# Moving the second layer's adaptive-modulation products from the vector engine to GpSimd, interleaved with the MLP weight splits

A Trainium2 kernel in raw Bass, reviewed for correctness before it was run.

## The reference

~~~python
import math
import jax, jax.numpy as jnp
from jax import lax
import numpy as np
D_MODEL = 1024
BATCH = 1
SEQ = 1024
DEPTH = 2
DEC_BATCH = 1
DEC_SEQ = 32
PAST_LEN = 256
CHUNK = 64
QBLOCK = 128
HEAD_DIM = 64
N_RET = 6
N_FOX = 6
N_DIFF = 6
DIFF_QK = HEAD_DIM // 2
RET_W = N_RET * HEAD_DIM
FOX_W = N_FOX * HEAD_DIM
DIFF_W = N_DIFF * HEAD_DIM
MIX_W = RET_W + FOX_W + DIFF_W
IN_W = 4 * RET_W + 3 * FOX_W + N_FOX + 3 * DIFF_W
D_FF = 4 * D_MODEL
ROPE_THETA = 10000.0
EPS = 1e-6
FORGET_BIAS = 3.0
kernel_name = 'hybrid_streaming_encoder_step'
def _split_points():
    sizes = [RET_W] * 4 + [FOX_W] * 3 + [N_FOX] + [DIFF_W] * 3
    return [int(s) for s in np.cumsum(sizes)[:-1]]
def _rmsnorm(x, g):
    xf = x.astype(jnp.float32)
    y = xf * lax.rsqrt(jnp.mean(xf * xf, axis=-1, keepdims=True) + EPS)
    return (y * g.astype(jnp.float32)).astype(x.dtype)
def _group_norm(x, g, b):
    B, L = x.shape[0], x.shape[1]
    xf = x.astype(jnp.float32)
    mu = jnp.mean(xf, axis=-1, keepdims=True)
    xc = xf - mu
    y = (xc * lax.rsqrt(jnp.mean(xc * xc, axis=-1, keepdims=True) + EPS)).reshape(B, L, -1)
    return (y * g.astype(jnp.float32) + b.astype(jnp.float32)).astype(x.dtype)
def _head_rmsnorm(x, g):
    B, L = x.shape[0], x.shape[1]
    xf = x.astype(jnp.float32)
    y = (xf * lax.rsqrt(jnp.mean(xf * xf, axis=-1, keepdims=True) + EPS)).reshape(B, L, -1)
    return (y * g.astype(jnp.float32)).astype(x.dtype)
def _rope(x, pos):
    half = x.shape[-1] // 2
    inv = ROPE_THETA ** (-jnp.arange(half, dtype=jnp.float32) / half)
    ang = pos.astype(jnp.float32)[:, None] * inv[None, :]
    shp = (1, x.shape[1]) + (1,) * (x.ndim - 3) + (half,)
    cos = jnp.cos(ang).reshape(shp)
    sin = jnp.sin(ang).reshape(shp)
    xf = x.astype(jnp.float32)
    x1, x2 = xf[..., :half], xf[..., half:]
    return jnp.concatenate([x1 * cos - x2 * sin, x1 * sin + x2 * cos], axis=-1).astype(x.dtype)
def _retention(q, k, v, s0):
    B, L, H, dk = q.shape
    C = min(CHUNK, L)
    n = L // C
    log_g = jnp.log1p(-jnp.exp2(-5.0 - jnp.arange(H, dtype=jnp.float32)))
    qc = q.astype(jnp.float32).reshape(B, n, C, H, dk)
    kc = k.astype(jnp.float32).reshape(B, n, C, H, dk) * (dk ** -0.5)
    vc = v.astype(jnp.float32).reshape(B, n, C, H, -1)
    idx = jnp.arange(C, dtype=jnp.float32)
    intra_decay = jnp.exp(log_g[:, None, None] * jnp.abs(idx[:, None] - idx[None, :]))
    scores = jnp.einsum('bnihd,bnjhd->bnhij', qc, kc) * intra_decay
    intra = jnp.einsum('bnhij,bnjhe->bnihe', scores, vc)
    k_w = jnp.exp((C - 1.0 - idx)[:, None] * log_g[None, :])
    u = jnp.einsum('bnjhd,bnjhe->nbhde', kc * k_w[:, :, None], vc)
    chunk_decay = jnp.exp(C * log_g)[:, None, None]
    def step(s, u_c):
        return chunk_decay * s + u_c, s
    s_last, s_before = lax.scan(step, s0.astype(jnp.float32), u)
    q_w = jnp.exp((idx + 1.0)[:, None] * log_g[None, :])
    cross = jnp.einsum('bnihd,nbhde->bnihe', qc * q_w[:, :, None], s_before)
    out = (intra + cross).reshape(B, L, H, -1)
    return out.astype(q.dtype), s_last
def _fox_attention(q, k, v, fq, fk, q_pos, k_pos):
    B, Lq, H, d = q.shape
    qb_len = min(QBLOCK, Lq)
    nb = Lq // qb_len
    scale = d ** -0.5
    q_blocks = q.reshape(B, nb, qb_len, H, d).transpose(1, 0, 2, 3, 4)
    f_blocks = fq.reshape(B, nb, qb_len, H).transpose(1, 0, 2, 3)
    p_blocks = q_pos.reshape(nb, qb_len)
    fk_t = jnp.transpose(fk, (0, 2, 1))[:, :, None, :]
    def block(args):
        qq, fqq, pq = args
        s = jnp.einsum('bqhd,bkhd->bhqk', qq, k, preferred_element_type=jnp.float32) * scale
        s = s + jnp.transpose(fqq, (0, 2, 1))[:, :, :, None] - fk_t
        mask = k_pos[None, :] <= pq[:, None]
        p = jax.nn.softmax(jnp.where(mask, s, -jnp.inf), axis=-1)
        return jnp.einsum('bhqk,bkhd->bqhd', p.astype(v.dtype), v)
    out = lax.map(block, (q_blocks, f_blocks, p_blocks))
    return out.transpose(1, 0, 2, 3, 4).reshape(B, Lq, H, d)
def _diff_attention(q, k, v, lam, q_pos, k_pos):
    B, Lq, H, _, dq = q.shape
    qb_len = min(QBLOCK, Lq)
    nb = Lq // qb_len
    scale = dq ** -0.5
    q_blocks = q.reshape(B, nb, qb_len, H, 2, dq).transpose(1, 0, 2, 3, 4, 5)
    p_blocks = q_pos.reshape(nb, qb_len)
    k_chunk = k_pos // CHUNK
    def block(args):
        qq, pq = args
        s = jnp.einsum('bqhcd,bkhcd->cbhqk', qq, k, preferred_element_type=jnp.float32) * scale
        mask = k_chunk[None, :] <= (pq // CHUNK)[:, None]
        p = jax.nn.softmax(jnp.where(mask, s, -jnp.inf), axis=-1)
        a = p[0] - lam * p[1]
        return jnp.einsum('bhqk,bkhd->bqhd', a.astype(v.dtype), v)
    out = lax.map(block, (q_blocks, p_blocks))
    return out.transpose(1, 0, 2, 3, 4).reshape(B, Lq, H, -1)
def _token_mixers(h, pos, k_pos, past, lam_init, w_in, b_forget, ret_norm_g, ret_norm_b,
                  lam_q1, lam_k1, lam_q2, lam_k2, diff_norm_g):
    B, L, _ = h.shape
    proj = h @ w_in
    rq, rk, rv, rg, fq, fk, fv, ff, dq, dk, dv = jnp.split(proj, _split_points(), axis=-1)
    rq = _rope(rq.reshape(B, L, N_RET, HEAD_DIM), pos)
    rk = _rope(rk.reshape(B, L, N_RET, HEAD_DIM), pos)
    rv = rv.reshape(B, L, N_RET, HEAD_DIM)
    fq = fq.reshape(B, L, N_FOX, HEAD_DIM)
    fk = fk.reshape(B, L, N_FOX, HEAD_DIM)
    fv = fv.reshape(B, L, N_FOX, HEAD_DIM)
    logf = jax.nn.log_sigmoid(ff.astype(jnp.float32) + b_forget.astype(jnp.float32))
    dq = _rope(dq.reshape(B, L, N_DIFF, 2, DIFF_QK), pos)
    dk = _rope(dk.reshape(B, L, N_DIFF, 2, DIFF_QK), pos).reshape(B, L, N_DIFF, HEAD_DIM)
    dv = dv.reshape(B, L, N_DIFF, HEAD_DIM)
    if past is None:
        s0 = jnp.zeros((B, N_RET, HEAD_DIM, HEAD_DIM), jnp.float32)
        fk_all, fv_all, logf_all, dk_all, dv_all = fk, fv, logf, dk, dv
    else:
        pfk, pfv, plogf, pdk, pdv, s0 = past
        fk_all = jnp.concatenate([pfk.astype(fk.dtype), fk], axis=1)
        fv_all = jnp.concatenate([pfv.astype(fv.dtype), fv], axis=1)
        logf_all = jnp.concatenate([plogf.astype(jnp.float32), logf], axis=1)
        dk_all = jnp.concatenate([pdk.astype(dk.dtype), dk], axis=1)
        dv_all = jnp.concatenate([pdv.astype(dv.dtype), dv], axis=1)
    r_out, s_new = _retention(rq, rk, rv, s0)
    r_out = jax.nn.silu(rg) * _group_norm(r_out, ret_norm_g, ret_norm_b)
    f_cum = jnp.cumsum(logf_all, axis=1)
    f_out = _fox_attention(fq, fk_all, fv_all, f_cum[:, -L:], f_cum, pos, k_pos)
    lq1, lk1 = lam_q1.astype(jnp.float32), lam_k1.astype(jnp.float32)
    lq2, lk2 = lam_q2.astype(jnp.float32), lam_k2.astype(jnp.float32)
    lam = jnp.exp(jnp.sum(lq1 * lk1)) - jnp.exp(jnp.sum(lq2 * lk2)) + lam_init
    d_out = _diff_attention(dq, dk_all.reshape(B, -1, N_DIFF, 2, DIFF_QK), dv_all, lam, pos, k_pos)
    d_out = _head_rmsnorm(d_out, diff_norm_g) * (1.0 - lam_init)
    mix = jnp.concatenate([r_out, f_out.reshape(B, L, FOX_W), d_out.astype(r_out.dtype)], axis=-1)
    return mix, (fk, fv, logf, dk, dv, s_new)
def _trunk_layer(x, c, pos, k_pos, past, lam_init, norm1_g, norm2_g, w_ada, b_ada, w_in, b_forget,
                 ret_norm_g, ret_norm_b, lam_q1, lam_k1, lam_q2, lam_k2, diff_norm_g, w_out, w_up, w_down):
    mod = jax.nn.silu(c) @ w_ada + b_ada
    sh1, sc1, g1, sh2, sc2, g2 = jnp.split(mod[:, None, :], 6, axis=-1)
    h = _rmsnorm(x, norm1_g) * (1.0 + sc1) + sh1
    mix, new_state = _token_mixers(h, pos, k_pos, past, lam_init, w_in, b_forget, ret_norm_g, ret_norm_b,
                                   lam_q1, lam_k1, lam_q2, lam_k2, diff_norm_g)
    x = x + g1 * (mix @ w_out)
    h = _rmsnorm(x, norm2_g) * (1.0 + sc2) + sh2
    x = x + g2 * (jnp.square(jax.nn.relu(h @ w_up)) @ w_down)
    return x, new_state
def setup_inputs(seed: int = 0) -> dict:
    key = jax.random.key(seed)
    ks = jax.random.split(key, 32)
    f32 = jnp.float32
    def nrm(k, shape, scale):
        return jax.random.normal(k, shape, f32) * scale
    return {
        'x_prompt': nrm(ks[0], (BATCH, SEQ, D_MODEL), 1.0),
        'x_sample': nrm(ks[1], (DEC_BATCH, DEC_SEQ, D_MODEL), 1.0),
        'cache_fox_k': nrm(ks[2], (DEPTH, DEC_BATCH, PAST_LEN, N_FOX, HEAD_DIM), 1.0),
        'cache_fox_v': nrm(ks[3], (DEPTH, DEC_BATCH, PAST_LEN, N_FOX, HEAD_DIM), 1.0),
        'cache_fox_logf': jax.nn.log_sigmoid(nrm(ks[4], (DEPTH, DEC_BATCH, PAST_LEN, N_FOX), 1.0) + FORGET_BIAS),
        'cache_diff_k': nrm(ks[5], (DEPTH, DEC_BATCH, PAST_LEN, N_DIFF, HEAD_DIM), 1.0),
        'cache_diff_v': nrm(ks[6], (DEPTH, DEC_BATCH, PAST_LEN, N_DIFF, HEAD_DIM), 1.0),
        'state_ret': nrm(ks[7], (DEPTH, DEC_BATCH, N_RET, HEAD_DIM, HEAD_DIM), 0.5),
        'c_prompt': nrm(ks[8], (BATCH, D_MODEL), 1.0),
        'c_sample': nrm(ks[9], (DEC_BATCH, D_MODEL), 1.0),
        'norm1_g': 1.0 + nrm(ks[10], (DEPTH, D_MODEL), 0.05),
        'norm2_g': 1.0 + nrm(ks[11], (DEPTH, D_MODEL), 0.05),
        'w_ada': nrm(ks[12], (DEPTH, D_MODEL, 6 * D_MODEL), D_MODEL ** -0.5),
        'b_ada': nrm(ks[13], (DEPTH, 6 * D_MODEL), 0.02),
        'w_in': nrm(ks[14], (DEPTH, D_MODEL, IN_W), D_MODEL ** -0.5),
        'b_forget': FORGET_BIAS + nrm(ks[15], (DEPTH, N_FOX), 0.1),
        'ret_norm_g': 1.0 + nrm(ks[16], (DEPTH, RET_W), 0.05),
        'ret_norm_b': nrm(ks[17], (DEPTH, RET_W), 0.02),
        'lam_q1': nrm(ks[18], (DEPTH, DIFF_QK), 0.1),
        'lam_k1': nrm(ks[19], (DEPTH, DIFF_QK), 0.1),
        'lam_q2': nrm(ks[20], (DEPTH, DIFF_QK), 0.1),
        'lam_k2': nrm(ks[21], (DEPTH, DIFF_QK), 0.1),
        'diff_norm_g': 1.0 + nrm(ks[22], (DEPTH, DIFF_W), 0.05),
        'w_out': nrm(ks[23], (DEPTH, MIX_W, D_MODEL), MIX_W ** -0.5),
        'w_up': nrm(ks[24], (DEPTH, D_MODEL, D_FF), D_MODEL ** -0.5),
        'w_down': nrm(ks[25], (DEPTH, D_FF, D_MODEL), D_FF ** -0.5),
        'final_g': 1.0 + nrm(ks[26], (D_MODEL,), 0.05),
    }
def reference(x_prompt, x_sample, cache_fox_k, cache_fox_v, cache_fox_logf, cache_diff_k, cache_diff_v,
              state_ret, c_prompt, c_sample, norm1_g, norm2_g, w_ada, b_ada, w_in, b_forget,
              ret_norm_g, ret_norm_b, lam_q1, lam_k1, lam_q2, lam_k2, diff_norm_g, w_out, w_up, w_down,
              final_g):
    lp = x_prompt.shape[1]
    ls = x_sample.shape[1]
    past_len = cache_fox_k.shape[2]
    p_pos = jnp.arange(lp, dtype=jnp.int32)
    s_pos = past_len + jnp.arange(ls, dtype=jnp.int32)
    s_kpos = jnp.arange(past_len + ls, dtype=jnp.int32)
    xp, xs = x_prompt, x_sample
    p_new, s_new = [], []
    for li in range(DEPTH):
        lam_init = 0.8 - 0.6 * math.exp(-0.3 * li)
        layer_w = (norm1_g[li], norm2_g[li], w_ada[li], b_ada[li], w_in[li], b_forget[li],
                   ret_norm_g[li], ret_norm_b[li], lam_q1[li], lam_k1[li], lam_q2[li], lam_k2[li],
                   diff_norm_g[li], w_out[li], w_up[li], w_down[li])
        xp, ps = _trunk_layer(xp, c_prompt, p_pos, p_pos, None, lam_init, *layer_w)
        past = (cache_fox_k[li], cache_fox_v[li], cache_fox_logf[li], cache_diff_k[li], cache_diff_v[li],
                state_ret[li])
        xs, ss = _trunk_layer(xs, c_sample, s_pos, s_kpos, past, lam_init, *layer_w)
        p_new.append(ps)
        s_new.append(ss)
    y_prompt = _rmsnorm(xp, final_g)
    y_sample = _rmsnorm(xs, final_g)
    p_fox_k = jnp.stack([s[0] for s in p_new])
    p_fox_v = jnp.stack([s[1] for s in p_new])
    p_fox_logf = jnp.stack([s[2] for s in p_new])
    p_diff_k = jnp.stack([s[3] for s in p_new])
    p_diff_v = jnp.stack([s[4] for s in p_new])
    p_ret_state = jnp.stack([s[5] for s in p_new])
    s_fox_k = jnp.stack([s[0] for s in s_new])
    s_fox_v = jnp.stack([s[1] for s in s_new])
    s_fox_logf = jnp.stack([s[2] for s in s_new])
    s_diff_k = jnp.stack([s[3] for s in s_new])
    s_diff_v = jnp.stack([s[4] for s in s_new])
    s_ret_state = jnp.stack([s[5] for s in s_new])
    return (y_prompt, y_sample, p_fox_k, p_fox_v, p_fox_logf, p_diff_k, p_diff_v, p_ret_state,
            s_fox_k, s_fox_v, s_fox_logf, s_diff_k, s_diff_v, s_ret_state)
_drawn_inputs = setup_inputs
def setup_inputs(seed=0):
    import zlib
    import numpy as np
    out = dict(_drawn_inputs(seed))
    spreads = {}
    factors = {'cache_fox_logf': 12.008,
     'ret_norm_g': 3.54,
     'ret_norm_b': 8.0,
     'lam_q1': 3.147,
     'lam_q2': 2.898,
     'lam_k2': 5.83,
     'diff_norm_g': 2.706}
    for name, (base, spread) in spreads.items():
        noise = np.random.default_rng([zlib.crc32(name.encode()), seed]).standard_normal(out[name].shape)
        drawn = base * np.exp(spread * noise) if base else spread * noise
        out[name] = __import__('jax').numpy.asarray(drawn.astype(out[name].dtype))
    for name, factor in factors.items():
        out[name] = (out[name] * factor).astype(out[name].dtype)
    return out
~~~

## The kernel before

This version passed the check below.

Parts that the change does not touch are left out, as marked.

~~~python
import numpy as np
import concourse.bass as bass
import concourse.mybir as mybir
D, FF, L = 1024, 4096, 2
TP, TS, PAST, CHUNK = 1024, 32, 256, 64
T = TP + TS
KB = D // 128
HD, PAIRS = 64, 3
GW = 352
GROUPS = T // GW
QT = 9
NKEY = T + PAST
UNIT = 1024
UNITS = [4, 3, 3]
OUT_UNITS = 4
MLP_CHUNKS, FB = 8, 4
PAIR_BASE = [0, 16, 29]
OUT_BASE = [12, 25, 38]
MLP_BASE = 42
NU = MLP_BASE + 8 * MLP_CHUNKS
ADA_CHUNKS, ADA_W, ADA_SLOTS = 8, 768, 4
EXP_AND_LN, LN_FINE = 6, 5
SQS = 6
EPS = 1e-6
NEG = -1e30
PHASES = 11
PRIME = 3
# ... lines 28 to 43 left out
PRODUCTS = key_products()
NP = len(PRODUCTS)
BLOCK_END = [i for i, p in enumerate(PRODUCTS) if p[8]]
COMPONENTS = [0, 2, 4]
ROW_STEPS = [0, 1, 2, 3, 4, "turn 0", 5, 6, 7, 8, "turn 1"]
STEPS = [[], ["gates 0", "gates 1", "gates 2"] + ROW_STEPS, ROW_STEPS]
GATE_COLUMNS = [(0, 512), (512, 512), (1024, NKEY - 1024)]
EARLY_AT = [[], [1, 2, 3, 5, 6, 7, 8], [5, 6, 7, 8]]
TURNED_TILES = [range(0, 4), range(4, 9)]
STEP_AT = [3, 4, 5, 6, 7, 8, 9, 10, 11, 12]
STORES = [0, 4, 4]
PROJ_BANK = [6, 0, 0]
MS_BANK = [6, 4, 7]
GATE_BANK = [6, 7, 3]
EARLY = [0, 1, 2]
Q_CHUNKS = [(0, 384), (384, 768), (768, T)]
K_CHUNKS = [(0, 384), (384, 768), (768, NKEY)]
# ... lines 61 to 79 left out
def build(nc, I, O):
    F32, F32R, BF = mybir.dt.float32, mybir.dt.float32r, mybir.dt.bfloat16
    ALU, ACT, AX = mybir.AluOpType, mybir.ActivationFunctionType, mybir.AxisListType
# ... lines 83 to 95 left out
    h_lo = sb("h_lo", [128, KB * T], F32R)
    w_hi = sb("w_hi", [128, 3, UNIT], F32R)
    w_lo = sb("w_lo", [128, 3, UNIT], F32R)
    raw = sb("raw", [128, 2, UNIT])
    ident = sb("ident", [128, 128])
    mean_of = sb("mean_of", [128, 128])
# ... lines 102 to 111 left out
    consts = sb("consts", [128, 4])
    cond = sb("cond", [128, KB, 2])
    cond_e = sb("cond_e", [128, KB, 2])
    mod_of = [sb(f"mod{li}", [128, 48, 2]) for li in range(L)]
# ... lines 116 to 139 left out
    sq_b, mlp_end = at("sq_b", [128, 2, GW], F32, e)
    ada_w, e = at("ada_w", [128, ADA_SLOTS, ADA_W], F32, mlp_end)
    ada_acc, _ = at("ada_acc", [128, 2, 2, ADA_W], F32, e)
    sq, e = at("sq", [128, SQS, GW], F32, region_b)
    tn, e = at("tn", [128, 2, GW], F32, e)
# ... lines 145 to 147 left out
    qT, e = at("qT", [128, T], F32, e)
    v_tok, e = at("v_tok", [128, 11, 3, HD], F32, e)
    pT, _ = at("pT", [128, 2, 512], F32, e)
    qk_tok, e = at("qk_tok", [128, 2, 256], F32, e)
    rope_tmp, e = at("rope_tmp", [128, 512], F32, e)
    own = e
    o_tok, e = at("o_tok", [128, QT, 128], F32, own)
    gate, e = at("gate", [128, T], F32, e)
    states, e = at("states", [128, 19, HD], F32, e)
    s_mix, e = at("s_mix", [128, 2, 128], F32, e)
    decay, e = at("decay", [128, 2, 128], F32, e)
    sq_r, _ = at("sq_r", [128, QT * 128], F32, e)
    stack_k, stack_q = [None, None], [None, None]
    e = own
    for z in range(2):
        stack_k[z], e = at(f"stack_k{z}", [128, NKEY], F32R, e)
        stack_q[z], e = at(f"stack_q{z}", [128, T], F32R, e)
    cum_bf, _ = at("cum_bf", [128, NKEY], BF, e)
    v_flat = v_tok[:].rearrange("p t y d -> p t (y d)")
    fz, e = at("fz", [6, T], F32, region_b)
    fe, e = at("fe", [6, T], F32, e)
    cum, e = at("cum", [6, NKEY], F32, e)
    cum_mid, e = at("cum_mid", [6, NKEY], BF, e)
    tri, e = at("tri", [128, 128 + 512], F32, e)
    lf_tok, e = at("lf_tok", [128, 11, 6], F32, e)
    wf_raw, e = at("wf_raw", [128, 176], F32, e)
    wf_hi, e = at("wf_hi", [128, 176], F32R, e)
    wf_lo, e = at("wf_lo", [128, 176], F32R, e)
    assert e <= own + 2 * 4 * (NKEY + T)
    ps = nc.alloc_psum_tensor("ps", [128, 8, 512], F32)
    psf = ps[:].rearrange("p b c -> p (b c)")
    def S(name):
        return nc.alloc_semaphore(name)
    passed, const_in, x_in, layer_in, act_self, dve_self, pool_hi = S("passed"), S("const_in"), S("x_in"), S("layer_in"), S("act_self"), S("dve_self"), S("pool_hi")
    act_done, dve_done = S("act_done"), S("dve_done")
    ada_in = [S(f"ada_in{i}") for i in range(ADA_SLOTS)]
    raw_in = [S("raw_in0"), S("raw_in1")]
    raw_used, w_ready, w_used = S("raw_used"), S("w_ready"), S("w_used")
    cond_exp, cond_ready = S("cond_exp"), S("cond_ready")
    ada_done, mod_ps, mod_kept, scaled_in = S("ada_done"), S("mod_ps"), S("mod_kept"), S("scaled_in")
    lam_dot, lam_exp = S("lam_dot"), S("lam_exp")
    sq_ready, sq_ready_dve, sq_used, rb_ready, tn_ready, hi_ready, lo_ready = [
        S(n) for n in ("sq_ready", "sq_ready_dve", "sq_used", "rb_ready", "tn_ready", "hi_ready", "lo_ready")]
    up_ps, up_relu, up_hi, up_lo, down_ps, down_kept, sq_kept = [
        S(n) for n in ("up_ps", "up_relu", "up_hi", "up_lo", "down_ps", "down_kept", "sq_kept")]
    out_ps, out_kept = S("out_ps"), S("out_kept")
    y_ready, y_out = S("y_ready"), S("y_out")
    f_ps, f_exp, f_ln, f_z, f_log, f_turned, f_tok, f_cum, f_rows, f_wsplit, f_in, f_cache, f_out = [
        S(n) for n in ("f_ps", "f_exp", "f_ln", "f_z", "f_log", "f_turned", "f_tok", "f_cum", "f_rows", "f_wsplit", "f_in",
                       "f_cache", "f_out")]
    M = []
    for m in range(3):
        names = ["proj", "qk_kept", "v_kept", "turned", "qkT_kept", "o_ps", "o_kept", "stat", "rstd", "normed",
                 "mix_turned", "mix_hi_kept", "mix_lo_kept", "kv_out", "cache_k", "cache_v"]
        names += [["u_ps", "state_kept", "s_ps", "s_kept", "gate_ps", "gate_exp", "gate_kept", "y_pre", "y_gated",
                   "decay_in", "state_in", "state_out"],
                  ["step", "step_used", "k_high", "q_high", "copies", "low", "parts", "st", "exped", "pv", "inverse",
                   "blocked", "framed"],
                  ["step", "step_used", "k_high", "q_high", "copies", "low", "parts", "st", "exped", "pv", "inverse",
                   "blocked", "framed", "at_zero", "fixed", "squared", "ms", "rstd_kept", "scaled"]][m]
        M.append({n: S(f"m{m}_{n}") for n in names})
    def head_of(m, a):
        return a if m == 1 else a // 2
    CONSTS = [(ident[:], "c_ident"), (mean_of[:], "c_mean"), (ident_bf[:], "c_ident_bf"), (mask_bf[:], "c_mask"),
              (sel[:], "c_sel"), (head_mean[:], "c_head_mean"), (rope_r[:], "c_rope_r"), (rope_d[:], "c_rope_d"), (kw_t[:], "c_kw"), (qw_t[:], "c_qw"),
              (cd_t[:], "c_cd"), (consts[:], "c_consts"), (final_g[:], "final_g"), (cond[:], "c")]
    LAYER = [[(ada_bias[:, li], "b_ada"), (norm_g[:, li], "norm_g"), (vec[:, li], "vec"), (bias_f[:, li:li + 1], "b_forget"),
              (lam_v[:, li], "lam"), (lam_c[:, li], "c_lam")] for li in range(L)]
    def settle(e):
        e.sem_inc(passed, 1)
    def from_layer(name, li):
        src = I[name][ds(li, 1)]
        dims = "abcdef"[:len(src.shape) - 1]
        return src.rearrange(f"o {' '.join(dims)} -> (o {dims[0]}) {' '.join(dims[1:])}")
    def pair_ap(a, n):
        src = a[ds(n, 1)]
        dims = "abcdef"[:len(src.shape) - 1]
        return src.rearrange(f"o {' '.join(dims)} -> (o {dims[0]}) {' '.join(dims[1:])}")
    def begin(e, li, p):
        e.wait_ge(act_done, li * PHASES + (p + PRIME))
        e.wait_ge(dve_done, li * PHASES + (p + PRIME))
    PASSES = [(w_hi, 0), (w_lo, 0), (w_hi, 1)]
    with nc.Block() as block:
        @block.sync
        def _(sp):
            def ada_load(li, f, u):
                g = (li * ADA_CHUNKS + f) * KB + u
                sp.wait_ge(ada_done, 2 * g + 2)
                sp.dma_start(ada_w[:, u % ADA_SLOTS, :], I["w_ada"][ds(g, 1)].rearrange(
                    "o p c -> (o p) c")).then_inc(ada_in[u % ADA_SLOTS], 16)
            def raw_load(u, s):
                sp.wait_ge(raw_used, u + (PRIME - 2))
                sp.dma_start(raw[:, s, :], I["w"][ds(u, 1)].rearrange("o p c -> (o p) c")).then_inc(raw_in[s], 16)
            for f in range(ADA_CHUNKS):
                for u in range(KB):
                    ada_load(0, f, u)
            for li in range(L):
                settle(sp)
                with sp.Fori(0, MLP_BASE // 2) as r:
                    for s in range(2):
                        raw_load(li * NU + r * 2 + s, s)
                settle(sp)
                with sp.Fori(0, MLP_CHUNKS) as f:
                    for u in range(8):
                        raw_load(f * 8 + (li * NU + MLP_BASE + u), u % 2)
                    if li + 1 < L:
                        sp.wait_ge(act_done, li * PHASES + (PRIME + 9))
                        sp.wait_ge(dve_done, li * PHASES + (PRIME + 9))
                        for u in range(KB):
                            ada_load(li + 1, f, u)
        @block.gpsimd
        def _(pool):
            pool.sem_inc(raw_used, PRIME - 1)
            def split(li, u, uc, slot, width, used):
                pool.wait_ge(raw_in[uc % 2], (li * (NU // 2) + (u - uc % 2) // 2 + 1 if isinstance(u, int) else u) * 16)
                pool.wait_ge(w_used, used)
                settle(pool)
                pool.tensor_copy(w_hi[:, slot, 0:width], raw[:, uc % 2, 0:width]).then_inc(pool_hi, 1)
                pool.wait_ge(pool_hi, 1)
                pool.sem_clear(pool_hi)
                pool.tensor_tensor(w_lo[:, slot, 0:width], raw[:, uc % 2, 0:width], w_hi[:, slot, 0:width].bitcast(F32),
                                   ALU.subtract).then_inc(w_ready, 1)
                pool.wait_ge(w_ready, li * NU + u + 1 if isinstance(u, int) else used_after[0])
                pool.sem_inc(raw_used, 1)
            def repeat(n, a):
                s = M[2]
                for c in range(3):
                    if c == 0:
                        pool.wait_ge(s["qkT_kept"], n * 9 + 9)
                        pool.wait_ge(s["cache_k"], (n + 1) * 16)
                        pool.wait_ge(s["st"], n * (4 * NP) + (a - 1) * NP)
                    row_k, row_q = {2: (32, 0), 3: (64, 32)}[a]
                    (k0, k1), (q0, q1) = K_CHUNKS[c], Q_CHUNKS[c]
                    settle(pool)
                    pool.tensor_copy(stack_k[a % 2][row_k:row_k + 32, k0:k1],
                                     kT[32 * a:32 * a + 32, k0:k1]).then_inc(pool_hi, 1)
                    pool.wait_ge(pool_hi, 1)
                    pool.sem_clear(pool_hi)
                    pool.tensor_copy(stack_q[a % 2][row_q:row_q + 32, q0:q1],
                                     qT[32 * a:32 * a + 32, q0:q1]).then_inc(s["copies"], 1)
                    pool.wait_ge(s["copies"], n * 12 + split_count(2, a, c))
            used_after = [None]
            for li in range(L):
                slots = []
                for m in range(3):
                    slots += [2, 0, 1, 1][:UNITS[m]] * PAIRS + [0, 1] * (OUT_UNITS // 2)
                for u, slot in enumerate(slots):
                    before = [v for v in range(u) if slots[v] == slot]
                    last = before[-1] + 1 if before else 0
                    split(li, u, u, slot, UNIT, li * NU + (last + 1))
                    if u >= PAIR_BASE[2] and u < OUT_BASE[2] and (u - PAIR_BASE[2]) % 3 == 2:
                        for a in (2, 3):
                            repeat(li * PAIRS + (u - PAIR_BASE[2]) // 3, a)
                settle(pool)
                with pool.Fori(0, 4 * MLP_CHUNKS) as r:
                    for s in range(2):
                        used_after[0] = li * NU + r * 2 + (MLP_BASE + s + 1)
                        split(li, li * (NU // 2) + r + (MLP_BASE // 2 + 1), s, s, UNIT,
                              li * NU + r * 2 + (MLP_BASE + s - 1 + 1))
        @block.tensor
        def _(pe):
            mm = nc.tensor.matmul
            turn = nc.tensor.transpose
            pe.sem_inc(w_used, 1)
            pe.sem_inc(sq_used, SQS)
            pe.wait_ge(const_in, 16 * len(CONSTS))
            pe.wait_ge(cond_ready, 1)
            def ada_sum(li, f, buf):
                g = li * ADA_CHUNKS + f
                pe.wait_ge(ada_done, g * (2 * KB) + (2 * KB + 2 * ADA_SLOTS))
                pe.wait_ge(mod_kept, g + 1)
                settle(pe)
                for b in range(ADA_W // 128):
                    for q in range(2):
                        last = mm(ps[:, 7, 2 * b + q:2 * b + q + 1], ada_acc[:, buf, q, b * 128:(b + 1) * 128], consts[:, 1:2],
                                  start=True, stop=True)
                last.then_inc(mod_ps, 1)
            def norm(li, c):
                for g in range(GROUPS):
                    for k in range(KB):
                        if g == 0 and k % 2:
                            pe.wait_ge(sq_ready_dve, c * 4 + (k // 2 + 1))
                        else:
                            pe.wait_ge(sq_ready, c * 20 + (k // 2 + 1 if g == 0 else g * KB + k - 3))
                        mm(ps[:, g, 0:GW], mean_of[:], sq[:, (g * KB + k) % SQS, :], start=(k == 0),
                           stop=(k == KB - 1)).then_inc(sq_used, 1)
            def pairs(m, li):
                s = M[m]
                if m:
                    begin(pe, li, [2, 5, 7][m])
                settle(pe)
                with pe.Fori(0, PAIRS) as j:
                    n = li * PAIRS + j
                    ub = li * NU + j * UNITS[m] + PAIR_BASE[m]
                    def turn_qk(t):
                        r, bank = rows(t), 4 + t % 2
                        if t == 0 and m == 0:
                            pe.wait_ge(s["mix_hi_kept"], n * 3 + 1)
# ... lines 346 to 449 left out
            def step(m, s, n, a, k):
                NC, NS = COMPONENTS[m], len(STEPS[m])
# ... lines 452 to 494 left out
            def attention(m, s, n):
                NC, NS = COMPONENTS[m], len(STEPS[m])
# ... lines 497 to 551 left out
            def out_proj(m, li):
                begin(pe, li, [3, 6, 8][m])
                c = li * 3 + m
                settle(pe)
                with pe.Fori(0, 2) as r:
                    for s in range(2):
                        pe.wait_ge(w_ready, li * NU + r * 2 + (OUT_BASE[m] + s + 1))
                        for o in range(2):
                            for g in range(GROUPS):
# ... lines 561 to 669 left out
        def _(act):
            own_ = Chain(act, act_self)
            A = nc.scalar.activation
# ... lines 673 to 688 left out
            act.wait_ge(const_in, 16 * len(CONSTS))
            A(cond_e[:], cond[:], ACT.Exp, scale=-1.0, bias=zero).then_inc(cond_exp, 1)
            def done():
                own_.restart(settle)
# ... lines 693 to 815 left out
            def high(m, s, n, a, c, part):
                NC = COMPONENTS[m]
# ... lines 818 to 842 left out
            def attention(m, s, n, j):
                NC = COMPONENTS[m]
# ... lines 845 to 851 left out
                def inverse(a, qb):
# ... lines 853 to 860 left out
                    if qb == 0:
                        split = a + 1 if m == 1 or a % 2 else a + 2
                        act.wait_ge(s["low"], n * (NC * 3) + 3 * split)
                        act.wait_ge(s["copies"], n * (NC * 3) + 3 * split)
                        if m == 2 and a == 2:
                            act.wait_ge(s["at_zero"], n * 3 + 3)
# ... lines 867 to 977 left out
        def _(dve):
# ... lines 979 to 991 left out
            link(v.reciprocal(cond_e[:], cond_e[:]))
            v.tensor_tensor(cond[:], cond[:], cond_e[:], ALU.mult).then_inc(cond_ready, 1)
            own_.restart(settle)
            def done():
                own_.restart(settle)
                settle(dve)
                dve.drain().then_inc(dve_done, 1)
            def ada_unit(li, f, u, buf):
                g = li * ADA_CHUNKS + f
                dve.wait_ge(ada_in[u % ADA_SLOTS], (g * (KB // ADA_SLOTS) + (u // ADA_SLOTS + 1)) * 16)
                for q in range(2):
                    w, acc = ada_w[:, u % ADA_SLOTS, :], ada_acc[:, buf, q, :]
                    if u:
                        dve.wait_ge(ada_done, g * (2 * KB) + (2 * (u - 1) + q + 1 + 2 * ADA_SLOTS))
                        v.scalar_tensor_tensor(acc, w, cond[:, u, q:q + 1], acc, ALU.mult, ALU.add).then_inc(ada_done, 1)
                    else:
                        v.tensor_scalar(acc, w, cond[:, u, q:q + 1], None, ALU.mult).then_inc(ada_done, 1)
            def ada_kept(li, f):
                n = ADA_W // 128
                dve.wait_ge(mod_ps, li * ADA_CHUNKS + f + 1)
                settle(dve)
                v.tensor_tensor(mod_of[li][:, f * n:(f + 1) * n, :] if isinstance(f, int) else mod_of[li][:, ds(f * n, n), :],
                                ps[:, 7, 0:2 * n].rearrange("p (b s) -> p b s", b=n),
                                (ada_bias[:, li, f * n:(f + 1) * n] if isinstance(f, int) else ada_bias[:, li, ds(f * n, n)])
                                .unsqueeze(2).to_broadcast([128, n, 2]), ALU.add).then_inc(mod_kept, 1)
            def lambdas():
                for li in range(L):
                    for i in range(2):
                        v.tensor_tensor_reduce(lam_p[:], lam_v[:, li, 2 * i, :], lam_v[:, li, 2 * i + 1, :], 1.0, 0.0, ALU.mult,
                                               ALU.add, lam_s[:, li, i:i + 1]).then_inc(lam_dot, 1)
                        dve.wait_ge(lam_dot, li * 2 + (i + 1))
                    own_.mark(v.tensor_scalar(vec[:, li, 2, :], vec[:, li, 2, :], lam_c[:, li, 1:2], None, ALU.mult))
# ... lines 1024 to 1027 left out
            def ada(li):
                begin(dve, li, 0)
                if li == 0:
                    dve.wait_ge(layer_in, L * 16 * len(LAYER[0]))
                    lambdas()
                    for f in range(ADA_CHUNKS):
                        for u in range(KB):
                            if f >= 2 and u == 0:
                                dve.wait_ge(mod_ps, f - 1)
                            ada_unit(0, f, u, f % 2)
                            if u == 2 and f:
                                ada_kept(0, f - 1)
                    ada_kept(0, ADA_CHUNKS - 1)
                dve.wait_ge(mod_kept, (li + 1) * ADA_CHUNKS + 1)
                for w in range(2):
                    own_.mark(v.scalar_tensor_tensor(scale_in[:, li, w, :, :], mod_of[li][:, 24 * w + 8:24 * w + 16, :], 1.0,
# ... lines 1044 to 1046 left out
            def square(c, k):
                dve.wait_ge(sq_used, c * 24 + (k + 1))
                v.tensor_tensor(sq[:, k % SQS, :], x[:, k * T:k * T + GW], x[:, k * T:k * T + GW],
                                ALU.mult).then_inc(sq_ready_dve, 1)
            def norm(li, c, which, p):
                begin(dve, li, p)
# ... lines 1053 to 1081 left out
            def rotate(m, t, bank):
# ... lines 1083 to 1086 left out
                G = 256 // (2 * half)
# ... lines 1088 to 1093 left out
                sin = tab[0:r, t, 1, :].unsqueeze(1).to_broadcast([r, G, half])
                own_.mark(v.tensor_tensor(both[:, :, 0, :], src[:, :, 0, :], cos, ALU.mult))
                own_.mark(v.tensor_tensor(both[:, :, 1, :], src[:, :, 1, :], cos, ALU.mult))
                own_.mark(v.tensor_tensor(t2, src[:, :, 1, :], sin, ALU.mult))
                link(v.tensor_tensor(t1, src[:, :, 0, :], sin, ALU.mult))
                own_.mark(v.tensor_tensor(dst[:, :, 0, :], both[:, :, 0, :], t2, ALU.subtract))
                return v.tensor_tensor(dst[:, :, 1, :], both[:, :, 1, :], t1, ALU.add)
            def pairs(m, li):
                s = M[m]
# ... lines 1103 to 1109 left out
                settle(dve)
                with dve.Fori(0, PAIRS) as j:
                    n = li * PAIRS + j
                    if m == 1:
# ... lines 1114 to 1116 left out
                    for t in range(QT):
# ... lines 1118 to 1124 left out
                        else:
# ... lines 1126 to 1132 left out
                            else:
                                link(last)
                                for h in range(2):
                                    last = v.tensor_scalar(o_tok[0:r, t, 64 * h:64 * h + 64],
                                                           qk_tok[0:r, t % 2, 128 + 64 * h:192 + 64 * h],
                                                           kw_t[0:r, t // 8, ds(j * 2 + h, 1)], None, ALU.mult)
                                last.then_inc(s["qk_kept"], 1)
                        for k, at_ in enumerate(EARLY_AT[m]):
# ... lines 1141 to 1149 left out
            def retention(s, n, j):
# ... lines 1151 to 1154 left out
                own_.mark(v.scalar_tensor_tensor(states[:, 18, :], states[:, 17, :], cd_t[:, 1, ds(j, 1)], ps[:, 2, 0:64],
                                                 ALU.mult, ALU.add))
                for c in range(16):
                    last = v.scalar_tensor_tensor(states[:, c + 1, :], states[:, c, :], cd_t[:, 0, ds(j, 1)],
                                                  ps[:, c % 2, 64 * (c // 2):64 * (c // 2) + 64], ALU.mult, ALU.add)
                    if c < 15:
                        link(last)
                last.then_inc(s["state_kept"], 1)
                for g in range(GROUPS):
                    z = gate[:, g * GW:(g + 1) * GW]
                    dve.wait_ge(s["gate_exp"], n * 3 + (g + 1))
                    v.tensor_tensor(z, z, ps[:, GATE_BANK[g], 0:GW], ALU.mult).then_inc(s["gate_kept"], 1)
                def decayed(i):
                    t, h = divmod(i, 2)
# ... lines 1169 to 1172 left out
                    v.tensor_tensor(s_mix[0:r, i % 2, 0:r], ps[0:r, 4 + i % 2, 0:r], decay[0:r, h, 0:r],
                                    ALU.mult).then_inc(s["s_kept"], 1)
                decayed(0)
                for i in range(18):
# ... lines 1177 to 1181 left out
                    v.tensor_scalar(o_tok[0:r, t, 64 * h:64 * h + 64], ps[0:r, 6 + i % 2, 0:64],
                                    qw_t[0:r, ds(j * 2 + h, 1)], None, ALU.mult).then_inc(s["o_kept"], 1)
            def low(m, s, n, a, c):
                NC = COMPONENTS[m]
# ... lines 1186 to 1199 left out
            def step(m, s, n, a, k):
                NC, NS = COMPONENTS[m], len(STEPS[m])
# ... lines 1202 to 1227 left out
            def attention(m, s, n, j, li):
                NC, NS = COMPONENTS[m], len(STEPS[m])
                def block(a, qb):
# ... lines 1231 to 1234 left out
                    dve.wait_ge(s["inverse"], n * (NC * 3) + (o + 1))
                    last = v.tensor_tensor(dst, ps[64 * h:64 * h + 64, 6 + o % 2, 0:w], dst, ALU.mult)
                    if m == 2 and a % 2:
                        link(last)
                        last = v.scalar_tensor_tensor(y, dst, lam_n[64 * h:64 * h + 64, li:li + 1], y, ALU.mult, ALU.add)
                    last.then_inc(s["blocked"], 1)
                for a in range(EARLY[m]):
# ... lines 1242 to 1256 left out
            def post(m, s, n, j, li):
                if m == 0:
                    dve.wait_ge(s["o_kept"], n * 18 + 18)
                    o = o_tok[:].rearrange("p t (h d) -> p (t h) d", h=2)
                    sqs = sq_r[:].rearrange("p (a d) -> p a d", d=64)
                    link(v.tensor_reduce(st3[:], o, AX.X, ALU.add))
                    link(v.tensor_scalar(st3[:], st3[:], 1.0 / HD, None, ALU.mult))
                    link(v.tensor_tensor(o, o, st3[:].unsqueeze(2).to_broadcast([128, 18, 64]), ALU.subtract))
                    link(v.tensor_tensor(sqs, o, o, ALU.mult))
                    v.tensor_reduce(st1[:], sqs, AX.X, ALU.add).then_inc(s["stat"], 1)
                    dve.wait_ge(s["rstd"], n + 1)
                    v.tensor_tensor(o, o, st2[:].unsqueeze(2).to_broadcast([128, 18, 64]), ALU.mult).then_inc(s["normed"], 1)
                    for i, (bank, c0, w) in enumerate(((4, 0, 512), (5, 512, 512), (3, 1024, 32))):
                        y = sq_r[:, c0:c0 + w]
                        dve.wait_ge(s["y_pre"], n * 3 + (i + 1))
                        if i == 0:
                            dve.wait_ge(s["gate_kept"], n * 3 + 3)
                        v.tensor_tensor(y, y, gate[:, c0:c0 + w], ALU.mult).then_inc(s["y_gated"], 1)
                        dve.wait_ge(s["mix_hi_kept"], n * 3 + (i + 2))
                        v.tensor_tensor(mix_lo[:, ds(j * T + c0, w)], y, mix_hi[:, ds(j * T + c0, w)].bitcast(F32),
                                        ALU.subtract).then_inc(s["mix_lo_kept"], 1)
                    return
                for g in range(GROUPS):
                    z = qT[:, g * GW:(g + 1) * GW]
                    if m == 2:
                        dve.wait_ge(s["rstd_kept"], n * 3 + (g + 2))
                        v.scalar_tensor_tensor(z, z, vec[:, li, 2, ds(j, 1)], kT[:, g * GW:(g + 1) * GW], ALU.mult,
                                               ALU.mult).then_inc(s["scaled"], 1)
                    dve.wait_ge(s["mix_hi_kept"], n * 3 + (g + 2))
                    v.tensor_tensor(mix_lo[:, ds(j * T + g * GW, GW)], z, mix_hi[:, ds(j * T + g * GW, GW)].bitcast(F32),
                                    ALU.subtract).then_inc(s["mix_lo_kept"], 1)
            def residual(i, o, g, gain, out_sem):
                for a, b, q in segments(g):
                    xs = x[:, o + a:o + b] if isinstance(o, int) else x[:, ds(o + a, b - a)]
                    gs = gain(q)
                    last = v.scalar_tensor_tensor(xs, ps[:, i % 6, a - g * GW:b - g * GW], gs, xs, ALU.mult, ALU.add)
                last.then_inc(out_sem, 1)
            def out_proj(m, li):
                begin(dve, li, [3, 6, 8][m])
                c = li * 3 + m
                settle(dve)
                with dve.Fori(0, 2) as r:
                    for i in range(12):
                        dve.wait_ge(out_ps, c * 24 + r * 12 + (i + 1))
# ... lines 1301 to 1303 left out
            def forget(li):
# ... lines 1305 to 1310 left out
                for g in range(GROUPS):
                    last = own_.mark(v.tensor_scalar(fz[:, g * GW:(g + 1) * GW], ps[0:6, g, 0:GW], bias_f[:, li:li + 1], None, ALU.add))
                own_.wait(last)
                v.scalar_tensor_tensor(fe[:], fz[:], -1.0, fz[:], ALU.mult, ALU.max).then_inc(f_z, 1)
                dve.wait_ge(f_z, li + 1)
                link(v.tensor_scalar(fz[:], fz[:], 0.0, None, ALU.min))
                dve.wait_ge(f_ln, li + 1)
                v.tensor_tensor(fz[:], fz[:], fe[:], ALU.subtract).then_inc(f_log, 1)
                dve.wait_ge(f_turned, li + 1)
                for t in range(QT):
                    r = rows(t)
                    last = v.tensor_copy(lf_tok[0:r, t, :], ps[0:r, 3, 8 * t:8 * t + 6])
                last.then_inc(f_tok, 1)
                dve.wait_ge(f_cum, li + 1)
                own_.mark(v.tensor_copy(cum[:, 0:TP], psf[0:6, 4 * 512:4 * 512 + TP]))
                own_.mark(v.tensor_copy(cum[:, TP:T], ps[0:6, 6, PAST:PAST + TS]))
                link(v.tensor_copy(cum[:, T:NKEY], ps[0:6, 6, 0:PAST]))
                link(v.tensor_copy(cum_bf[0:6, :], cum[:]))
                link(v.tensor_tensor(cum[:], cum[:], cum_bf[0:6, :], ALU.subtract))
                own_.mark(v.tensor_copy(cum_bf[32:38, :], cum[:]))
                link(v.tensor_copy(cum_mid[:], cum[:]))
                link(v.tensor_tensor(cum_bf[64:70, :], cum[:], cum_mid[:], ALU.subtract))
                done()
            def mlp(li):
                begin(dve, li, 10)
                settle(dve)
                with dve.Fori(0, MLP_CHUNKS) as f:
                    n = li * MLP_CHUNKS + f
                    for b in range(FB):
                        for g in range(GROUPS):
                            i = b * 3 + g
                            dve.wait_ge(up_relu, n * 12 + (i + 1))
                            v.tensor_tensor(sq_b[:, i % 2, :], relu_b[:, i % 2, :], relu_b[:, i % 2, :],
                                            ALU.mult).then_inc(sq_kept, 1)
                            dve.wait_ge(sq_kept, n * 12 + (i + 1))
                            dve.wait_ge(up_hi, n * 12 + (i + 1))
                            c0 = b * T + g * GW
                            v.tensor_tensor(act_lo[:, c0:c0 + GW], sq_b[:, i % 2, :], act_hi[:, c0:c0 + GW].bitcast(F32),
                                            ALU.subtract).then_inc(up_lo, 1)
                    dve.wait_ge(up_lo, n * 12 + 13)
                    for i in range(24):
                        dve.wait_ge(down_ps, n * 24 + (i + 1))
                        b, g = divmod(i, 3)
                        residual(i, b * T, g, lambda q: mod_of[li][:, 40 + b, q:q + 1], down_kept)
                        if li + 1 < L and i % 2 == 0 and i < 2 * KB:
                            if i == 0:
                                dve.wait_ge(mod_ps, (li + 1) * ADA_CHUNKS + f)
                            ada_unit(li + 1, f, i // 2, 0)
                    dve.wait_ge(down_kept, n * 24 + 30)
                    if li + 1 < L:
                        ada_kept(li + 1, f)
                done()
            for li in range(L):
                ada(li)
                norm(li, li * 2, 0, 1)
                pairs(0, li)
                out_proj(0, li)
                forget(li)
                pairs(1, li)
                out_proj(1, li)
                pairs(2, li)
                out_proj(2, li)
                norm(li, li * 2 + 1, 1, 9)
                mlp(li)
            dve.wait_ge(act_done, L * PHASES + PRIME)
            for k in range(1, KB, 2):
                square(2 * L, k)
            for g in range(GROUPS):
                dve.wait_ge(rb_ready, 2 * L * 3 + g + 1)
                for k in range(KB):
                    xs = x[:, k * T + g * GW:k * T + (g + 1) * GW]
                    v.scalar_tensor_tensor(xs, xs, final_g[:, k:k + 1], rb[:, g % 2, :], ALU.mult, ALU.mult).then_inc(
                        y_ready, 1)
def tables():
    f = np.float32
    pos = np.concatenate([np.arange(TP), PAST + np.arange(TS), np.zeros(96)]).astype(f)
    def rope(half):
        inv = f(10000.0) ** (-np.arange(half, dtype=f) / f(half))
        ang = pos[:, None] * inv[None, :]
        both = np.stack([np.cos(ang), np.sin(ang)], 1).astype(f)
        return np.ascontiguousarray(both.reshape(QT, 128, 2, half).transpose(1, 0, 2, 3))
    g = 1.0 - 2.0 ** (-5.0 - np.arange(6, dtype=np.float64))
    p = np.arange(128)
    kw = np.zeros((128, 2, 6))
    kw[:, 0] = g[None] ** (CHUNK - 1.0 - (p % CHUNK))[:, None] * HD ** -0.5
    kw[:, 1] = g[None] ** (TS - 1.0 - (p % TS))[:, None] * HD ** -0.5
    qw = g[None] ** (p % CHUNK + 1.0)[:, None]
# ... lines 1398 to 1409 left out
    consts = np.tile(np.array([[EPS, 1.0, 0.0, 0.0]]), (128, 1))
    consts[64:67, 3], consts[96:98, 3] = -1.0, 1.0
    lam = np.array([0.8 - 0.6 * np.exp(-0.3 * li) for li in range(L)])
    c_lam = np.tile(np.stack([lam, 1.0 - lam], 1)[:, None, :], (1, 128, 1))
# ... lines 1414 to 1420 left out
def laid_out(i):
# ... lines 1422 to 1432 left out
    a["c"] = c(cc.reshape(2, KB, 128).transpose(2, 1, 0))
    ada = i["w_ada"].reshape(L, KB, 128, ADA_CHUNKS, ADA_W).transpose(0, 3, 1, 2, 4)
    a["w_ada"] = c(ada.reshape(L * ADA_CHUNKS * KB, 128, ADA_W))
    w = unit(i["w_in"][:, :, :4 * 384 + 3 * 384], 128)
    wd = unit(i["w_in"][:, :, 7 * 384 + 6:], 128)
# ... lines 1438 to 1441 left out
    order += [wd[:, [6 + j, j, 3 + j]] for j in range(3)] + [outs[2]]
    up = unit(i["w_up"], 128).reshape(L, MLP_CHUNKS, 4, 128, UNIT)
    down = i["w_down"].reshape(L * MLP_CHUNKS, FB, 128, 4, 256).transpose(0, 3, 2, 1, 4)
    down = down.reshape(L, MLP_CHUNKS, 4, 128, UNIT)
    order += [np.concatenate([up, down], 2).reshape(L, 8 * MLP_CHUNKS, 128, UNIT)]
    a["w"] = c(np.concatenate(order, 1).reshape(L * NU, 128, UNIT))
    wf = i["w_in"][:, :, 7 * 384:7 * 384 + 6].reshape(L, KB, 128, 6).transpose(0, 2, 1, 3).reshape(L, 128, 48)
    a["w_forget"] = c(np.concatenate([wf, np.zeros((L, 128, 128), np.float32)], 2))
# ... lines 1450 to 1464 left out
OUTPUTS = {"y": (128, KB, T), "k0": (L * 3, 128, T), "k1": (L * 3, 128, T), "v_p0": (L * 3, 128, 8, 128),
           "v_p1": (L * 3, 128, 8, 128), "v_s0": (L * 3, TS, 128), "v_s1": (L * 3, TS, 128), "logf": (L, 6, T),
           "state_p": (L * 3, 128, HD), "state_s": (L * 3, 128, HD)}
def kernel(**inputs):
    import concourse.bacc as bacc
    from concourse.bass_utils import run_bass_kernel_spmd
    nc = bacc.Bacc("TRN2", target_bir_lowering=False, num_devices=1)
    arrays = {**laid_out(inputs), **tables()}
    I = {n: nc.dram_tensor(f"in_{n}", a.shape, mybir.dt.from_np(a.dtype), kind="ExternalInput").ap()
         for n, a in arrays.items()}
    O = {n: nc.dram_tensor(f"out_{n}", s, mybir.dt.float32, kind="ExternalOutput").ap() for n, s in OUTPUTS.items()}
# ... lines 1476 to 1496 left out
~~~

## The change

The MLP loop of layer 0 also computes layer 1's modulation vector from streamed `w_ada` tiles, and the vector engine carried that work between its residual updates. The change gives it to GpSimd. After each weight split, GpSimd multiplies one `w_ada` tile by the two condition columns and adds the products into `ada_acc`, using the second accumulator buffer as scratch and a new semaphore `ada_part` between product and sum. The GpSimd MLP loop is rewritten to run per chunk with eight splits, so that each split is paired with one unit, and the vector engine keeps only the final `ada_kept`.

~~~diff
--- before.py
+++ after.py
@@ -183,9 +183,9 @@
     ada_in = [S(f"ada_in{i}") for i in range(ADA_SLOTS)]
     raw_in = [S("raw_in0"), S("raw_in1")]
     raw_used, w_ready, w_used = S("raw_used"), S("w_ready"), S("w_used")
     cond_exp, cond_ready = S("cond_exp"), S("cond_ready")
-    ada_done, mod_ps, mod_kept, scaled_in = S("ada_done"), S("mod_ps"), S("mod_kept"), S("scaled_in")
+    ada_done, ada_part, mod_ps, mod_kept = S("ada_done"), S("ada_part"), S("mod_ps"), S("mod_kept")
     lam_dot, lam_exp = S("lam_dot"), S("lam_exp")
     sq_ready, sq_ready_dve, sq_used, rb_ready, tn_ready, hi_ready, lo_ready = [
         S(n) for n in ("sq_ready", "sq_ready_dve", "sq_used", "rb_ready", "tn_ready", "hi_ready", "lo_ready")]
     up_ps, up_relu, up_hi, up_lo, down_ps, down_kept, sq_kept = [
@@ -285,8 +285,23 @@
                     pool.sem_clear(pool_hi)
                     pool.tensor_copy(stack_q[a % 2][row_q:row_q + 32, q0:q1],
                                      qT[32 * a:32 * a + 32, q0:q1]).then_inc(s["copies"], 1)
                     pool.wait_ge(s["copies"], n * 12 + split_count(2, a, c))
+            def ada_unit(li, f, u):
+                g = li * ADA_CHUNKS + f
+                pool.wait_ge(ada_in[u % ADA_SLOTS], (g * (KB // ADA_SLOTS) + (u // ADA_SLOTS + 1)) * 16)
+                w = ada_w[:, u % ADA_SLOTS, :]
+                if u:
+                    pool.wait_ge(ada_done, g * (2 * KB) + (2 * u + 2 * ADA_SLOTS))
+                for q in range(2):
+                    settle(pool)
+                    last = pool.tensor_scalar(ada_acc[:, 1 if u else 0, q, :], w, cond[:, u, q:q + 1], None, ALU.mult)
+                    last.then_inc(ada_part if u else ada_done, 1)
+                for q in range(2 if u else 0):
+                    pool.wait_ge(ada_part, ((li - 1) * ADA_CHUNKS + f) * (2 * KB - 2) + (2 * (u - 1) + q + 1))
+                    settle(pool)
+                    pool.tensor_tensor(ada_acc[:, 0, q, :], ada_acc[:, 0, q, :], ada_acc[:, 1, q, :],
+                                       ALU.add).then_inc(ada_done, 1)
             used_after = [None]
             for li in range(L):
                 slots = []
                 for m in range(3):
@@ -298,13 +313,17 @@
                     if u >= PAIR_BASE[2] and u < OUT_BASE[2] and (u - PAIR_BASE[2]) % 3 == 2:
                         for a in (2, 3):
                             repeat(li * PAIRS + (u - PAIR_BASE[2]) // 3, a)
                 settle(pool)
-                with pool.Fori(0, 4 * MLP_CHUNKS) as r:
-                    for s in range(2):
-                        used_after[0] = li * NU + r * 2 + (MLP_BASE + s + 1)
-                        split(li, li * (NU // 2) + r + (MLP_BASE // 2 + 1), s, s, UNIT,
-                              li * NU + r * 2 + (MLP_BASE + s - 1 + 1))
+                with pool.Fori(0, MLP_CHUNKS) as f:
+                    for u in range(8):
+                        used_after[0] = f * 8 + (li * NU + MLP_BASE + u + 1)
+                        split(li, f * 4 + (li * (NU // 2) + MLP_BASE // 2 + u // 2 + 1), u % 2, u % 2, UNIT,
+                              f * 8 + (li * NU + MLP_BASE + u))
+                        if li + 1 < L:
+                            if u == 0:
+                                pool.wait_ge(mod_ps, f + (li + 1) * ADA_CHUNKS)
+                            ada_unit(li + 1, f, u)
         @block.tensor
         def _(pe):
             mm = nc.tensor.matmul
             turn = nc.tensor.transpose
@@ -1351,12 +1370,8 @@
                     for i in range(24):
                         dve.wait_ge(down_ps, n * 24 + (i + 1))
                         b, g = divmod(i, 3)
                         residual(i, b * T, g, lambda q: mod_of[li][:, 40 + b, q:q + 1], down_kept)
-                        if li + 1 < L and i % 2 == 0 and i < 2 * KB:
-                            if i == 0:
-                                dve.wait_ge(mod_ps, (li + 1) * ADA_CHUNKS + f)
-                            ada_unit(li + 1, f, i // 2, 0)
                     dve.wait_ge(down_kept, n * 24 + 30)
                     if li + 1 < L:
                         ada_kept(li + 1, f)
                 done()
~~~

## The check

The check is the build for the chip, then a run in the instruction-level simulator with its race detector on. The run must end, and the outputs must be finite and agree with the reference within bounds. The ways it can end:

A. it passes
B. a data race: two accesses to the same memory (SBUF, PSUM or DRAM) that nothing orders, a PSUM bank conflict among them
C. a semaphore race: a wait that different increments can meet, or an increment or clear that is not ordered with a wait and can change what the wait sees
D. deadlock or hang: instructions wait on each other for ever, whether the build finds the cycle, the simulator stops, or the run times out
E. NaN or inf turns up in an output or on the way
F. wrong values: finite, but they differ from the reference by more than the check allows
G. a read of memory that was never written or still holds another tile's data, or an access out of bounds
H. the build refuses the kernel: no space, an operand or instruction that the hardware rules do not allow, or a check of the builder such as low-precision accumulation
I. the chip stops the program with an error

## The review, before the run

**Rewritten split loop.** With `r*2 + s = 8f + u`, three values must match the old loop.
- The `raw_in` count is `f*4 + li*53 + 21 + u//2 + 1`, as before.
- The `w_used` wait is `8f + li*106 + 42 + u`, as before.
- `used_after` is one more than that, as before.

Slots `u % 2` also agree. Safe.

**`ada_part`.** It starts at 0 and gets 14 increments per chunk (units 1 to 7, two each). The wait is `f*14 + 2*(u-1) + q + 1`, since `(li - 1)` is 0 for the only call, `li = 1`. Safe.

**`ada_done`.** Unit 0 increments it on its products and later units on their sums, so it still rises by two per unit. The vector engine's 128 layer-0 increments come before GpSimd's. GpSimd waits for `mod_ps` of at least 8, and the last layer-0 `ada_sum` waited for `ada_done` at 7\*16 + 24 = 136, which is 128 plus the priming 8. One engine increments at a time.

**`ada_acc`.** Buffer 0 is rewritten at `u == 0` after `pool.wait_ge(mod_ps, f + (li + 1) * ADA_CHUNKS)`, so the tensor engine has finished reading the previous chunk. Buffer 1 is overwritten only after `ada_done` reaches `g*16 + 2u + 8`, when all earlier sums are complete. The read-after-write on GpSimd is held by semaphores.

**`cond` and overlaid memory.** `cond` is ordered transitively through `mod_ps`. The region shared with attention is ordered through `ada_in`, because SP issues those loads after waiting for `act_done` and `dve_done`. GpSimd touches no PSUM here.

**Dtypes and numerics.** Everything is fp32. Product then sum replaces a multiply-add chain, which costs a rounding at most.

**Semaphore list.** `scaled_in` gives way to `ada_part`, so the count is unchanged. No visible line uses `scaled_in`; hidden lines could.

**Order of waits between SP and GpSimd.** This deserves the least trust. SP's program is unchanged. In each MLP chunk it runs `for u in range(8): raw_load(...)` and only then `for u in range(KB): ada_load(li + 1, f, u)`. GpSimd now needs unit 0 of that same chunk directly after split `u = 0`.

Take `li = 0, f = 0`:
- `raw_used` is primed with `PRIME - 1` = 2 and rises by one per split. Before the MLP there are 42 splits; split `u = 0` is the 43rd, so `raw_used` is 45.
- `raw_load` of unit 42 + u waits for `u + (PRIME - 2)`, which is 43 + u here. Units 42, 43 and 44 need 43, 44 and 45 and pass. Unit 45 needs 46, and SP stops there.
- GpSimd enters `ada_unit(1, 0, 0)` and passes `mod_ps` at 8. It then waits for `ada_in[0]` at (8\*2 + 1)\*16 = 272.
- Layer 0 put 16 loads on slot 0, which is 256. The seventeenth is `ada_load(1, 0, 0)`, which SP issues only after `raw_load` of unit 49.
- Unit 49 needs `raw_used` at 50, hence 48 splits, through `u = 5` of this chunk. GpSimd cannot reach split `u = 1`.

SP waits for GpSimd's next split, and GpSimd waits for a load that SP has placed after that split. Nothing else visible loads `ada_w` or increments `raw_used`. The `w` buffer `raw` has two slots, so the loads cannot run further ahead.

The previous version escaped this because the vector engine did the waiting, while GpSimd kept splitting and let SP reach the `ada_load` calls. Interleaving each `ada_load` with the raw loads on SP, or running GpSimd's units one chunk behind the splits, would break the cycle.

No earlier failure is in sight. The changed code before the blocked wait consists of splits identical to the old ones.

Chances: A 3%, B 1%, C 2%, D 90%, E 0.5%, F 1%, G 0.5%, H 2%, I 0%.

Forecast: D

## The result

The version deadlocked.

~~~text
DeadlockException: Deadlock detected!
simulate(): machine quiescent with 6 timeline(s) still parked — deadlock:
  core 0 I-1108: parked on SemWait { wait: SyncWait { sync_type: semaphore, id: 109, ant_name: Some("ada_in0"), wait_mode: sem_ge_reg, wait_value: None, wait_reg: Some("Pool_tmp_1105") }, receive_overhead_ns: 8 }
  core 0 I-12069: parked on SemWait { wait: SyncWait { sync_type: semaphore, id: 133, ant_name: Some("up_ps"), wait_mode: sem_ge_reg, wait_value: None, wait_reg: Some("Activation_tmp_12066") }, receive_overhead_ns: 4 }
  core 0 I-16395: parked on SemWait { wait: SyncWait { sync_type: semaphore, id: 134, ant_name: Some("up_relu"), wait_mode: sem_ge_reg, wait_value: None, wait_reg: Some("DVE_tmp_16392") }, receive_overhead_ns: 7 }
  core 0 I-16397: parked on DeviceAcquire { device: Engine { engine: DVE, component: WAIT_STAGE }, role: OTHER, parts: DeviceParts { mask: 65535, mode: 0 } }
  core 0 I-19110: parked on SemWait { wait: SyncWait { sync_type: semaphore, id: 115, ant_name: Some("raw_used"), wait_mode: sem_ge_reg, wait_value: None, wait_reg: Some("SP_tmp_318") }, receive_overhead_ns: 0 }
  core 0 I-5638: parked on SemWait { wait: SyncWait { sync_type: semaphore, id: 116, ant_name: Some("w_ready"), wait_mode: sem_ge_reg, wait_value: None, wait_reg: Some("PE_tmp_5634") }, receive_overhead_ns: 12 }
  Core 0: PL waits for SP, SP waits for PL.
  The program has branches, so an instruction said to be still to come may never run.
  Core 0: PL is stuck at I-1108 (EventSemaphore, just before kernel.py:297): ada_in0 (Sem109) is 256 and must be >= 272. SP I-373 (DMACopy, kernel.py:236) would add 16, but comes 17 instructions after I-19110, where SP is stuck; 1 more instruction would add to it.
  Core 0: SP is stuck at I-19110 (FusedRegOps, just before kernel.py:240): raw_used (Sem115) is 45 and must be >= 46. PL I-1097 (EventSemaphore, just after kernel.py:268) adds 1 on each pass of its loop, and PL is stuck in that loop at I-1108; 57 more instructions would add to it.
  Core 0: PE is stuck at I-5638 (RegisterAlu, just before kernel.py:639): w_ready (Sem116) is 43 and must be >= 44. PL I-1093 (TensorTensor, kernel.py:268) adds 1 on each pass of its loop, and PL is stuck in that loop at I-1108; 57 more instructions would add to it.
  Core 0: DVE is stuck at I-16395 (TensorTensor, kernel.py:1362): up_relu (Sem134) is 3 and must be >= 4. ACT I-12049 (Activation, kernel.py:959) adds 1 on each pass of its loop, and ACT is stuck in that loop at I-12069; 23 more instructions would add to it.
[cut]
~~~

## The repair

A later version passed the same check. Against the failing version:

~~~diff
--- before.py
+++ after.py
@@ -244,22 +244,22 @@
             for li in range(L):
                 settle(sp)
                 with sp.Fori(0, MLP_BASE // 2) as r:
                     for s in range(2):
                         raw_load(li * NU + r * 2 + s, s)
                 settle(sp)
                 with sp.Fori(0, MLP_CHUNKS) as f:
                     for u in range(8):
                         raw_load(f * 8 + (li * NU + MLP_BASE + u), u % 2)
-                    if li + 1 < L:
-                        sp.wait_ge(act_done, li * PHASES + (PRIME + 9))
-                        sp.wait_ge(dve_done, li * PHASES + (PRIME + 9))
-                        for u in range(KB):
+                        if li + 1 < L:
+                            if u == 0:
+                                sp.wait_ge(act_done, li * PHASES + (PRIME + 9))
+                                sp.wait_ge(dve_done, li * PHASES + (PRIME + 9))
                             ada_load(li + 1, f, u)
         @block.gpsimd
         def _(pool):
             pool.sem_inc(raw_used, PRIME - 1)
             def split(li, u, uc, slot, width, used):
                 pool.wait_ge(raw_in[uc % 2], (li * (NU // 2) + (u - uc % 2) // 2 + 1 if isinstance(u, int) else u) * 16)
                 pool.wait_ge(w_used, used)
                 settle(pool)
                 pool.tensor_copy(w_hi[:, slot, 0:width], raw[:, uc % 2, 0:width]).then_inc(pool_hi, 1)
~~~

## Why

The fault is a mismatch of order between two programs, GpSimd's and SP's. The counts themselves agree.

**Code order on GpSimd.** In each MLP chunk of layer 0 the new loop runs `split(...)` for `u = 0`, then `pool.wait_ge(mod_ps, f + (li + 1) * ADA_CHUNKS)`, then `ada_unit(li + 1, f, u)`, and only then the split for `u = 1`. The first wait in `ada_unit` is on `ada_in[u % ADA_SLOTS]`. It needs the `w_ada` tile of the same chunk and unit.

**Code order on SP.** SP was not changed. In each of those chunks it runs all eight calls of `raw_load(f * 8 + (li * NU + MLP_BASE + u), u % 2)`. The eight calls of `ada_load(li + 1, f, u)` come after them.

**Numbers at `li = 0`, `f = 0`.**
- `raw_used` starts at `PRIME - 1` = 2. The 42 earlier splits and the split for `u = 0` bring it to 45.
- `raw_load` of unit 42 + u waits for 43 + u. Units 42, 43 and 44 pass. Unit 45 needs 46, so SP stops there: "raw_used (Sem115) is 45 and must be >= 46".
- Layer 0 loaded slot 0 sixteen times (two loads in each of eight chunks), which gives 256. Unit 0 of layer 1 has g = 8, so GpSimd waits for (8\*2 + 1)\*16 = 272: "ada_in0 (Sem109) is 256 and must be >= 272".
- The load that would bring 272 follows the `raw_load` of unit 49, which needs `raw_used` at 50. That takes splits through `u = 5`, and those for `u = 1` to `u = 5` lie behind GpSimd's blocked wait.

SP therefore waits for GpSimd's second split of the chunk, while GpSimd waits for a load that SP has placed five raw loads later. The tool says the same: "PL waits for SP, SP waits for PL."

The other parked engines follow from this. PE has `w_ready` at 43 (42 + 1) and needs 44, which is the split for `u = 1`. ACT waits for `up_ps`, and DVE waits for `up_relu`.

The version before avoided the cycle because DVE took the wait on `ada_in`. GpSimd kept splitting, so SP got through its eight raw loads and reached the `ada_load` calls.

**The repair.** Moving `ada_load(li + 1, f, u)` inside `for u in range(8):` removes the cycle, because SP now issues loads in the order in which GpSimd consumes them.
- `raw_load` of u needs the split of u - 2. The units GpSimd runs before that split go up to u - 3, and their tiles have already been issued.
- `ada_load` of u waits for `2 * g + 2`. With `ada_done` primed by 8, that means units up to u - 4 are finished, which is also earlier in GpSimd's order.

Each wait thus points to work that lies earlier in the other program. This cures the fault, and the later version passed.

The lines under `if u == 0:` do not break the cycle. They keep the `act_done` and `dve_done` waits ahead of the first `ada_load`, presumably because the `ada_w` memory is shared with earlier phases (part of its placement is in lines left out). Those waits now stand after the first raw load instead of the eighth. They ask for the phase at which the second norm may begin, and that phase needs no MLP weight. The printed repair changes only SP. GpSimd's arithmetic, `ada_part` and `ada_acc` were left as they were.

Splitting all eight units and then running all eight `ada_unit` calls in the same chunk would also fit SP's old order (not run). The line that primes `ada_done` is left out above; its value of 8 comes from the `2 * ADA_SLOTS` term in the waits.

## On a chip

The fault would also hang a chip, because the two engines wait on ordinary semaphores and no timing can break the cycle. This rests on the order of the waits in the code, and the Trainium skill's "Debugging Trainium Hangs" page lists an unsatisfiable set of semaphore waits as a cause of hangs. No run on a chip is shown.

## The review in hindsight

The review was right. The deciding step was to walk SP's unchanged program beside GpSimd's new one and to put numbers on both: "Unit 45 needs 46, and SP stops there" and "It then waits for `ada_in[0]` at (8\*2 + 1)\*16 = 272". The tool printed the same 45 against 46 and 256 against 272. Its first remedy, interleaving each `ada_load` with the raw loads, is the repair that passed.

Its second remedy has a real flaw: "or running GpSimd's units one chunk behind the splits, would break the cycle". It did not count the four `ada_w` slots. With SP's old order, `ada_load` of u = 4 in chunk f needs unit 0 of chunk f finished, because `sp.wait_ge(ada_done, 2 * g + 2)` allows only four tiles ahead. GpSimd, one chunk behind and alternating one split with one unit, would reach at most unit 0 of chunk f before needing a raw tile of chunk f + 1. SP issues that raw tile only after `ada_load` of u = 7, which needs unit 3. If the units interleave with the next chunk's splits, the two engines stick again (not run).

## What to carry to other kernels

When work that waits on a load moves to another engine, walk the unchanged issuing program beside the new consumer, and check that loads are issued in an order that the consumer's own waits permit. Correct totals do not help: here every count matched, and the order alone closed the cycle. Work out how far the issuer can run ahead on each buffer (two `raw` slots here), and see whether the needed load lies within that distance. Apply the same count to every buffer when proposing a new order as a fix.
